# A change to a kernel

A Trainium2 kernel in raw Bass. Each change is traced through the code before it is run; then its result is given, and at the end why.

## The inputs

From the reference program:

~~~python
D_MODEL = 1024
BATCH = 1
SEQ = 128
DEPTH = 2
DEC_BATCH = 1
DEC_SEQ = 256
PAST_LEN = 128
GRID_W = 64
CHUNK = 128
Q_BLOCK = 128
EPS = 1e-6
H_SSD = 8
P_SSD = 64
D_SSD = H_SSD * P_SSD
G_SSD = 2
N_SSD = 64
CONV_W = 5
CONV_DIM = D_SSD + 2 * G_SSD * N_SSD
SSD_PROJ = D_SSD + CONV_DIM + 2 * H_SSD
H_RET = 4
DK_RET = 64
DV_RET = 64
D_RET = H_RET * DV_RET
RET_PROJ = 2 * H_RET * DK_RET + 2 * H_RET * DV_RET
H_MLA = 4
Q_RANK = 256
KV_RANK = 128
NOPE_DIM = 64
ROPE_DIM = 32
V_DIM = 64
D_MLA = H_MLA * V_DIM
MLA_PROJ = Q_RANK + KV_RANK + ROPE_DIM
ROPE_BASE = 10000.0
D_MIX = D_SSD + D_RET + D_MLA
D_IN = SSD_PROJ + RET_PROJ + MLA_PROJ
D_FF = -(-8 * D_MODEL // (3 * 256)) * 256
kernel_name = 'hybrid_ssd_retention_mla_diffusion_step'
~~~

The reference program's inputs, by name, type and shape:

~~~text
x_prompt: float32 [1, 128, 1024]
x_sample: float32 [1, 256, 1024]
c: float32 [1, 1024]
state_ssd: float32 [1, 2, 2, 8, 64, 64]
state_ret: float32 [1, 2, 2, 4, 64, 64]
cache_mla_ckv: float32 [1, 2, 128, 128]
cache_mla_krope: float32 [1, 2, 128, 32]
c_ctx: float32 [1024]
w_ada: float32 [2, 1024, 6144]
b_ada: float32 [2, 6144]
norm1_w: float32 [2, 1024]
w_in: float32 [2, 1024, 2736]
ssd_conv_w: float32 [2, 5, 768]
ssd_conv_b: float32 [2, 768]
ssd_dt_bias: float32 [2, 2, 8]
ssd_A_log: float32 [2, 2, 8]
ssd_D: float32 [2, 8]
ssd_norm_w: float32 [2, 512]
ret_decay_logit: float32 [2, 2, 4]
ret_gn_w: float32 [2, 256]
mla_q_norm_w: float32 [2, 256]
mla_w_uq: float32 [2, 256, 384]
mla_kv_norm_w: float32 [2, 128]
mla_w_ukv: float32 [2, 128, 512]
w_out: float32 [2, 1024, 1024]
norm2_w: float32 [2, 1024]
ffn_w1: float32 [2, 1024, 5632]
ffn_w2: float32 [2, 2816, 1024]
final_norm_w: float32 [1024]
~~~

## The kernel

This version passes the check below. Parts that the changes do not touch are left out, as marked.

~~~python
from contextlib import ExitStack
import numpy as np
import concourse.bass as bass
from concourse import mybir
F32 = mybir.dt.float32
F32R = mybir.dt.float32r
BF16 = mybir.dt.bfloat16
ALU = mybir.AluOpType
ACT = mybir.ActivationFunctionType
AX_X = mybir.AxisListType.X
P = 128
D = 1024
KD = D // P
DEPTH = 2
CTX, LAT = 128, 256
T = CTX + LAT
NCH = T // P
EPS = 1e-6
HS, HSG, NS = 8, 4, 64
HR, HM = 4, 4
RANKQ, RANKKV, ROPE, NOPE = 256, 128, 32, 64
DFF = 2816
KF = DFF // P
KH2 = KF // 2
SCALE = float(NOPE + ROPE) ** -0.5
CONVW = 5
PADT = T + 8
CONVT = T + 4
CS = (0, 132, 260)
LATC = CS[1]
BLK = KD * 2 * P
# ... lines 32 to 34 left out
NB = N_WIN + N_WOUT + N_F1 + N_F2
PART_TILES = 8
TURNS = 5
CW = 32
ADA_BESIDE = {1: (0, 1), 2: (2, 3), 3: (4, 5), 4: (6, 7)}
def ada_order():
    turns = [(0, 1)]
    for layer in range(DEPTH):
        first = 6 * layer
        turns += [(first + 2,), (first + 3, first + 4)] + [(p,) for p in range(first + 5, min(first + 8, 6 * DEPTH))]
    return [(p, k) for turn in turns for k in range(KD) for p in turn]
assert DEPTH == 2
def columns(*widths):
    return np.concatenate([[0], np.cumsum(widths)]).tolist()
(C_N1, C_N2, C_CW, C_CB, C_SN, C_GN, C_QN, C_KN, C_DSK, C_DTB, C_ALOG, C_LGB, C_LGC, C_H0S, C_H0R, C_CKV, C_KR,
 C_UQ, C_UKV, SMALLW) = columns(KD, KD, CONVW * 6, 6, 4, 2, 2, 1, 4, 16, 16, 8, 4, 512, 256, P, P, 768, 512)
(K_ID, K_U, K_L, K_SU, K_SL, K_BD, K_ONE, K_PF, K_PB, K_IP, K_IB, K_COS, K_SIN, K_PERM, K_PC, K_EPS, K_BADA, K_FN,
 K_COND, K_SEL, CONSTW) = columns(*[P] * 11, LAT, LAT, NOPE + ROPE, 2, 1, DEPTH * 48, KD, 2 * KD, HS)
U_RQ, U_RK, U_RV, U_MQ, U_CKV, U_KR, U_Z, U_G = 0, 2, 4, 6, 8, 9, 10, 14
KR0 = NOPE
CUMR = (0, 64, 96)
DVE_STEPS = 74
RSTD = 6
SUMS = KD - 2
ATT = [(c, h) for c in range(NCH) for h in range(HM)]
NATT = len(ATT)
def program(nc, x_d, const_d, small_d, win_d, wdt_d, wout_d, wf1_d, wf2_d, wada_d, y_d, sssd_d, sret_d, ckv_d, kr_d):
    with ExitStack() as ctx:
        def sb(name, shape, dt=F32, stack=ctx):
            return stack.enter_context(nc.sbuf_tensor(name, shape, dt))
        def sem(name):
            return ctx.enter_context(nc.semaphore(name))
# ... lines 67 to 137 left out
        rexp_ready = sem("rexp_ready")
# ... lines 139 to 141 left out
        rvt_ready = sem("rvt_ready")
        rst_ps = sem("rst_ps")
# ... lines 144 to 146 left out
        qr_ready = sem("qr_ready")
        ry_ps = sem("ry_ps")
# ... lines 149 to 152 left out
        ck_ready = sem("ck_ready")
# ... lines 154 to 182 left out
        stored = sem("stored")
# ... lines 184 to 190 left out
        small = sb("small", [P, SMALLW])
# ... lines 192 to 199 left out
        ps = ctx.enter_context(nc.psum_tensor("ps", [P, 8, 512], F32))
# ... lines 201 to 205 left out
        with ExitStack() as region:
# ... lines 207 to 212 left out
            expa = sb("expa", [P, 16], F32, region)
            lg = sb("lg", [P, 12], F32, region)
            cum = sb("cum", [P, 2, NCH, HS], F32, region)
            tedt = sb("tedt", [P, 2, NCH, HS], F32, region)
            cd = sb("cd", [P, HS], F32, region)
            late = sb("late", [P, 512], F32, region)[:]
            hr = sb("hr", [P, 2, 2, 64], F32, region)
            sout = sb("sout", [P, 2, 256], F32, region)
            rout = sb("rout", [P, 2, 2, 64], F32, region)
            att = sb("att", [P, 4, NATT], F32, region)
            ter = sb("ter", [P, 2, HR], F32, region)
            cdr = sb("cdr", [P, 4], F32, region)
            with ExitStack() as part:
                v = sb("v", [P, 6, CONVT], F32, part)
                xt = sb("xt", [P, NCH, 512], F32, part)
                amat = sb("amat", [P, 2, HSG, P], F32, part)
                ew = sb("ew", [P, 2, HSG, P], F32, part)
                stm = sb("stm", [P, 2, 2, P], F32, part)
# ... lines 231 to 234 left out
                cumt = sb("cumt", [P, 2 * T], BF16, part)
                vte = [a[:, d].rearrange("p h i -> p (h i)") for a in (ew, amat) for d in range(2)]
            lat = slice(LATC + 2, LATC + 2 + LAT)
            rmt = [upad[:, 2 * d:2 * d + 2, lat].rearrange("p o (m i) -> p o m i", m=2) for d in range(2)]
            rm = upad[:, 4:6, lat].rearrange("p o (m i) -> p o m i", m=2)
            rq = [upad[:, 2 * d:2 * d + 2, 2:2 + CTX] for d in range(2)]
            kvt, qr = xt, ew[:, :, 0:2, :]
            rp = ew[:, :, 2:4, :]
            vtr = [stm[:, b].rearrange("p g i -> p (g i)") for b in range(2)]
            ry, ry2 = (xt[:].rearrange("p c n -> p (c n)")[:, b * 2 * T:(b + 1) * 2 * T]
                       .rearrange("p (m t) -> p m t", m=2) for b in range(2))
            with ExitStack() as part:
                kh = sb("kh", [P, HM, 512], F32, part)
                sb("attention_gap", [P, 6 * CONVT + NCH * 512 - HM * 512], F32, part)
                ck = sb("ck", [P, 512], F32, part)
                kr = sb("kr", [P, 512], F32, part)
                vm = sb("vm", [P, 4, 256], F32, part)
                rt = sb("rt", [P, 2, LAT], F32, part)
                qh = sb("qh", [P, HM, T], F32, part)
            pr, pt = (adas[:, b, 0:2 * T].rearrange("p (b t) -> p b t", b=2) for b in range(2))
        enter = (small[:, C_H0S:C_H0S + 512], late)
        halves = (slice(0, 64), slice(64, P))
        cum_rows = ps[:, 6:8, :].rearrange("p b t -> p (b t)")[:, 0:2 * T]
        def cc(k, n=P):
            return const[:, k:k + n]
        def sc(k, n=1):
            return small[:, k:k + n]
        def spread(ap, n, shape):
            return ap.unsqueeze(len(shape)).to_broadcast([P, *shape[1:], n])
        def over(ap, n):
            return ap.unsqueeze(1).to_broadcast([ap.shape[0], n, ap.shape[1]])
        ident, ones = cc(K_ID), cc(K_ONE)
        tri = (cc(K_U), cc(K_L))
        after = (cc(K_SL), cc(K_SU))
        eps = cc(K_EPS, 1)
        STATE_JOBS = ((0, 0), (0, 1), (1, 0), (2, 1))
        def beside_ffn(L, j):
            i = nc.s_assert_within(j + L * 2 + (N_F1 // 2 - 4), 1, N_F1 // 2 - 2,
                                   skip_runtime_bounds_check_because="the last layer does one iteration")
            p = nc.s_assert_within(j + L * 6 + 5, 5, 6 * DEPTH - 1,
                                   skip_runtime_bounds_check_because="the last layer does one iteration")
            return i, p, j + L * TURNS + 3
        block = ctx.enter_context(nc.Block())
        @block.sync
        def _(sp):
            def load_ada(p, k, w=1):
                for half in range(w):
                    b = k * w + half
                    sp.wait_ge(ada_used, p * KD + b + 1)
                    sp.dma_start(adas[:, b % 4, :], wada_d[p * KD + b]).then_inc(ada_in[b % 4], 16)
            def load_w(L, n, j, dst, src):
                sp.wait_ge(w_split, L * NB + n + 1)
                sp.dma_start(dst, src).then_inc(stage_in[j], 16)
            sp.dma_start(const[:], const_d).then_inc(const_in, 16)
            sp.dma_start(x[:], x_d).then_inc(x_in, 16)
            with sp.Fori(0, DEPTH) as L:
                load_w(L, 0, 0, stage[:, 0, 0:P], wdt_d[L])
                load_w(L, 1, 1, stage[:, 1, :], win_d[L * (N_WIN - 1)])
                sp.wait_ge(rstd_ready, L * RSTD + 1)
                sp.dma_start(small[:], small_d[L]).then_inc(small_in, 16)
                for n in range(2, N_WIN):
                    load_w(L, n, n % 2, stage[:, n % 2, :], win_d[L * (N_WIN - 1) + (n - 1)])
                    for k in ADA_BESIDE.get(n - 1, ()):
                        load_ada(L * 6 + 2, k)
                    if n == 8:
                        sp.wait_ge(ssd_state, L * 3 + 1)
                        sp.dma_start(sssd_d[L], sout[:].rearrange("p a b -> p (a b)")).then_inc(stored, 16)
                for i in range(2):
                    load_w(L, N_WIN + i, i, stage[:, i, :], wout_d[L * N_WOUT + i])
                for k in range(KD):
                    load_ada(L * 6 + 3, k, 2)
                sp.wait_ge(ret_state, L * 4 + 2)
                sp.dma_start(sret_d[L], rout[:].rearrange("p a b c -> p (a b c)")).then_inc(stored, 16)
                sp.wait_ge(ck_ready, L * 3 + 3)
                sp.dma_start(ckv_d[L], ck[:, 0:CTX]).then_inc(stored, 16)
                sp.dma_start(kr_d[L], u[KR0:KR0 + ROPE, U_KR, 0:CTX]).then_inc(stored, 16)
                for i in range(2, N_WOUT):
                    load_w(L, N_WIN + i, i % 2, stage[:, i % 2, :], wout_d[L * N_WOUT + i])
                for j in range(2):
                    load_w(L, j + N_WIN + N_WOUT, j, stage[:, j, :], wf1_d[L * N_F1 + j])
                def load_up(i):
                    for j in range(2):
                        load_w(L, i * 2 + (j + N_WIN + N_WOUT), j, stage[:, j, :], wf1_d[L * N_F1 + i * 2 + j])
                with sp.Fori(1, L * 2 + (N_F1 // 2 - 4)) as i:
                    load_up(i)
                with sp.Fori(0, 3 - L * 2) as t:
                    i, p, turn = beside_ffn(L, t)
                    load_up(i)
                    sp.wait_ge(rstd_ready, L * RSTD + 7)
                    for k in range(KD):
                        load_ada(p, k)
# ... lines 326 to 330 left out
            for k in range(0, KD, 2):
                sp.wait_ge(y_ready, k + 2)
                sp.dma_start(y_d[:, k:k + 2, :], sq[:, k:k + 2, :]).then_inc(stored, 16)
            sp.wait_ge(stored, 16 * (4 * DEPTH + KD // 2))
        @block.tensor
        def _(pe):
            mm, tp = nc.tensor.matmul, nc.tensor.transpose
            def split_mm(out, lhs, rhs, k, n):
                (ah, al), (bh, bl) = lhs, rhs
                mm(out, ah, bh, start=(k == 0), stop=False)
                mm(out, ah, bl, start=False, stop=False)
                return mm(out, al, bh, start=False, stop=(k == n - 1))
            def wtile(j, t):
                return whi[:, j, t * P:(t + 1) * P], wlo[:, j, t * P:(t + 1) * P]
            def hk(k, a=0, b=T):
                return h_hi[:, k, a:b], h_lo[:, k, a:b]
            def w_ready(L, n):
                pe.wait_ge(w_split, L * NB + n + 3)
            def wide_block(L, n, j):
                w_ready(L, n)
                for s in range(2):
                    for k in range(KD):
                        last = split_mm(ps[:, 2 * j + s, 0:T], wtile(j, 2 * k + s), hk(k), k, KD)
                last.then_inc(w_used, 1)
            def ada_block(p, k, w=1, first=False):
                for half in range(w):
                    b = k * w + half
                    src = adaf[:, b // 4, b % 4] if first and b < 12 else adas[:, b % 4]
                    if not first:
                        pe.wait_ge(ada_in[b % 4], p * 32 + 16 * (b // 4) - 32)
                    elif b % 4 == 0:
                        pe.wait_ge(ada_in[b // 4], 16)
                    for j in range(4):
                        last = mm(ps[j * CW:(j + 1) * CW, 4, half * 256:half * 256 + 256], cond[:, k, :],
                                  src[:, j * 256:(j + 1) * 256], start=(b == 0), stop=(b == w * KD - 1))
                    last.then_inc(ada_used, 1)
            def ada_turn(turn, w=1, bank=4):
                pe.wait_ge(ada_out, turn + 1)
                for i in range(2 * w):
                    last = tp(ps[:, bank, i * P:(i + 1) * P], adac[:, i * P:(i + 1) * P], ident)
                last.then_inc(ada_tr, 1)
            def add_square(first, k):
                pe.wait_ge(sq_ready, first + (k + 1))
                return mm(ps[:, 7, 0:T], ones, sq[:, k, :], start=(k == 0), stop=(k == KD - 1))
            def sum_squares(summed, total, squared, newest):
                pe.wait_ge(sq_summed, summed)
                mm(ps[:, 7, 0:T], ones, total, start=True, stop=False)
                pe.wait_ge(sq_ready, squared)
                mm(ps[:, 7, 0:T], ones, newest, start=False, stop=True).then_inc(ms_ready, 1)
# ... lines 380 to 388 left out
            with pe.Fori(0, DEPTH) as L:
# ... lines 390 to 399 left out
                def win_block(n):
                    if n == 2:
                        pe.wait_ge(dt_taken, L + 1)
                    if n >= 3:
                        pe.wait_ge(u_ready, L * (N_WIN - 1) + n - 2)
                    wide_block(L, n, n % 2)
                    for k in ADA_BESIDE.get(n, ()):
                        ada_block(L * 6 + 2, k)
# ... lines 408 to 434 left out
                def turn_values(c, bank):
                    for t in range(4):
                        last = tp(ps[:, bank, t * P:t * P + P], v[:, t, CS[c]:CS[c] + P], ident)
                    last.then_inc(tr_ps, 1)
# ... lines 439 to 504 left out
                def mean_square(n, tiles):
                    pe.wait_ge(gsq_ready, L * 4 + n)
                    for m, src in enumerate(tiles):
                        last = mm(ps[:, 7, 0:T], ones, src, start=(m == 0), stop=(m == len(tiles) - 1))
                    last.then_inc(ms_ready, 1)
                for s, (c, d) in enumerate(STATE_JOBS):
                    pe.wait_ge(kv_ready, L * 3 + max(c + 1, min(s + 1, 2)))
                    pe.wait_ge(rvt_ready, L * 4 + s + 1)
                    if s >= 2:
                        pe.wait_ge(ret_state, L * 4 + s - 1)
                    for r in range(HR):
                        o = (r % 2) * 64
                        last = mm(ps[o:o + 64, 5 + s % 2, (r // 2) * 64:(r // 2) * 64 + 64],
                                  kvt[:, c, r * 64:r * 64 + 64], vtr[s % 2][:, r * 64:r * 64 + 64], start=True, stop=True)
                    last.then_inc(rst_ps, 1)
                pe.wait_ge(ssd_y, L * 3 + 3)
                ada_block(L * 6 + 3, 0, 2)
                ada_block(L * 6 + 3, 1, 2)
                pe.wait_ge(ret_state, L * 4 + 4)
                pe.wait_ge(u_ready, L * (N_WIN - 1) + N_WIN - 1)
                for c in range(NCH):
# ... lines 526 to 533 left out
                        pe.wait_ge(rstd_ready, L * RSTD + 2 + c)
                    mean_square(c + 1, ([gsq[:, m, :] for m in range(4)], [gsq[:, m, :] for m in range(2)],
                                        [gsq[:, 2, :]])[c])
                    ada_block(L * 6 + 3, 2 + c, 2)
                    pe.wait_ge(rprob_ready, L * 3 + c + 1)
                    if c:
                        pe.wait_ge(qr_ready, L * 4 + 2 * c)
                    for r in range(HR):
                        rows = slice((r % 2) * 64, (r % 2) * 64 + 64)
                        m = r // 2
                        out = ps[rows, m, c * P:c * P + P]
                        last = mm(out, kvt[:, c, 256 + r * 64:320 + r * 64], rp[:, r % 2, r // 2, :], start=True, stop=(c == 0))
                        if c:
                            for d in range(2):
                                if (c, d) in ((1, 0), (2, 1)):
                                    st = small[rows, C_H0R + d * 128 + m * 64:C_H0R + d * 128 + m * 64 + 64]
                                else:
                                    st = hr[rows, d, m, :]
                                last = mm(out, st, qr[rows, d, m, :], start=False, stop=(d == 1))
                    last.then_inc(ry_ps, 1)
                hrow = slice(0, NOPE + ROPE)
                perm = const[hrow, K_PERM:K_PERM + NOPE + ROPE]
                mm(ps[hrow, 5, 0:LAT], perm, u[hrow, U_KR, CTX:T], start=True, stop=True).then_inc(krot_ps, 1)
                pe.wait_ge(ry_taken, L + 1)
                for m in range(2):
# ... lines 559 to 606 left out
                def wout_tile(half, m, bank):
                    n = N_WIN + 2 * half + m // 4
                    if m % 4 == 0:
                        w_ready(L, n)
                    for k in range(KW2):
                        last = split_mm(ps[:, bank, 0:T], wtile(n % 2, (m % 4) * KW2 + k), hk(half * KW2 + k), k, KW2)
                    last.then_inc(w_used if m % 4 == 3 else wo_ps, 1)
                def keys(c):
                    return (0, 1) if c == 0 else (CTX, 3)
# ... lines 616 to 658 left out
                def ffn_up(i, j):
                    pe.wait_ge(hid_ready, L * N_F1 + i * 2 + (j + 1))
                    wide_block(L, i * 2 + (j + N_WIN + N_WOUT), j)
# ... lines 662 to 684 left out
                def ffn_down(i, m, first=False):
                    pe.wait_ge(x_ready, L * 24 + i * 2 + (2 * KD + m))
                    for j in range(2):
                        if first and j:
                            pe.wait_ge(hid_lo_ready, L * KF + KF)
                        w_ready(L, i * 4 + (2 * m + j + N_WIN + N_WOUT + N_F1))
                        for t in range(KH2):
                            k = j * KH2 + t
                            last = split_mm(ps[:, m, 0:T], wtile(j, t), (hid_hi[:, k, :], hid_lo[:, k, :]), k, KF)
                        last.then_inc(w_used, 1)
# ... lines 695 to 702 left out
        def _(act):
            f = nc.scalar.activation
            def split_hi(L, n, j, width=BLK):
                act.wait_ge(w_used, L * NB + n + 1)
                act.wait_ge(stage_in[j], in_stage(L, n))
                f(whi[:, j, 0:width], stage[:, j, 0:width], ACT.Copy).then_inc(w_hi, 1)
            def in_stage(L, n):
                if isinstance(n, tuple):
                    i, k = n
                    return L * (16 * NB // 2) + i * 16 + 16 * (k // 2 + 1)
                return L * (16 * NB // 2) + 16 * (n // 2 + 1)
            def split_hi_at(L, i, k, j, width=BLK):
                act.wait_ge(w_used, L * NB + i * 2 + (k + 1))
                act.wait_ge(stage_in[j], in_stage(L, (i, k)))
                f(whi[:, j, 0:width], stage[:, j, 0:width], ACT.Copy).then_inc(w_hi, 1)
            def rstd(val, src, width, inv):
                act.wait_ge(ms_ready, val)
                act.wait_ge(rstd_ready, val)
                y = ny[:, 0:width, :]
                f(y, src, ACT.Ln, bias=eps, scale=inv).then_inc(ln_ready, 1)
                act.wait_ge(ln_ready, val)
                f(y, y, ACT.Exp, scale=-0.5).then_inc(y0_ready, 1)
            def square(k):
                f(sq[:, k, :], x[:, k, :], ACT.Square).then_inc(sq_ready, 1)
# ... lines 727 to 741 left out
            def ffn_tile(L, i, j, width):
                act.wait_ge(w_used, L * NB + i * 2 + (j + N_WIN + N_WOUT + 3))
                act.wait_ge(hid_ready, L * N_F1 + i * 2 + (j + 1))
                f(ny[:, j, :], ps[:, 2 * j, 0:T], ACT.Silu).then_inc(silu_ready, 1)
                split_hi_at(L, i, N_WIN + N_WOUT + j + 2, j, width)
                act.wait_ge(hid_ready, L * N_F1 + i * 2 + (j + 3))
                f(hid_hi[:, bass.ds(i * 2 + j, 1), :], nt[:, j:j + 1, :], ACT.Copy).then_inc(hid_hi_ready, 1)
            def mix_high(L, k, src):
                if k < 6:
                    act.wait_ge(mix_src, L * 6 + k + 1)
                f(h_hi[:, k, :], src, ACT.Copy).then_inc(mix_hi, 1)
            def use_exp_and_ln():
                nc.scalar.preload_act_table_set("natural_log_exp_and_others")
# ... lines 755 to 764 left out
            with act.Fori(0, DEPTH) as L:
# ... lines 766 to 771 left out
                def silu_channels(t):
                    act.wait_ge(conv_ready, L * 6 + t + 1)
                    f(v[:, t, :], v[:, t, :], ACT.Silu, bias=sc(C_CB + t)).then_inc(v_ready, 1)
# ... lines 775 to 797 left out
                f(cum[:].rearrange("p d c h -> p (d c h)"), ps[:, 5, 0:48], ACT.Copy).then_inc(cum_ready, 1)
                f(tedt[:].rearrange("p d c h -> p (d c h)"), ps[:, 5, 48:96], ACT.Exp).then_inc(cum_ready, 1)
                f(cd[:], ps[:, 5, 96:96 + HS], ACT.Exp).then_inc(cum_ready, 1)
                act.wait_ge(cumt_ps, L + 1)
                f(cumt[:], cum_rows, ACT.Copy).then_inc(cumt_hi, 1)
# ... lines 803 to 806 left out
                for g in range(2):
                    rows = slice(g * 64, g * 64 + 64)
                    for half in range(2):
                        f(cstack[half * 64:half * 64 + 64, g, :], v[rows, 5, CS[1]:CS[1] + LAT], ACT.Copy).then_inc(cc_ready, 1)
                win_out(4)
                for c in range(2):
                    act.wait_ge(tr_ps, L * 4 + c + 1)
                    f(xt[:, c, :], ps[:, 6 + c, :], ACT.Copy).then_inc(tr_ready, 1)
                act.wait_ge(tr_ps, L * 4 + 3)
                f(bt[:].rearrange("p c n -> p (c n)"), ps[:, 5, P:P + T], ACT.Copy).then_inc(tr_ready, 1)
                act.wait_ge(tr_ps, L * 4 + 4)
                f(xt[:, 2, :], ps[:, 0, :], ACT.Copy).then_inc(tr_ready, 1)
                win_out(5)
                for c in range(NCH):
                    for g in range(2):
                        q = 2 * c + g
                        if c:
                            act.wait_ge(row_ps, L * 6 + q + 1)
                            act.wait_ge(y_ps, L * 6 + q)
                            for d in range(2):
                                half = slice(d * 64, d * 64 + 64)
                                f(ec[half, g].rearrange("p h i -> p (h i)"), ps[half, 5 + d, :], ACT.Exp).then_inc(ec_ready, 1)
                        act.wait_ge(seg_ready, L * 6 + q + 1)
                        w = ew[:, q % 2].rearrange("p h i -> p (h i)")
                        f(w, w, ACT.Exp).then_inc(e_ready, 1)
                        if q == 5:
                            for cr in range(NCH - 1):
                                act.wait_ge(kv_ps, L * 3 + cr + 1)
                                f(kvt[:, cr, :], ps[:, 5 + cr, :], ACT.Copy).then_inc(kv_ready, 1)
                        win_out(6 + q)
                        if q == 5:
                            act.wait_ge(y_ps, L * 6 + 6)
                            act.wait_ge(kv_ps, L * 3 + NCH)
                            f(kvt[:, NCH - 1, :], ps[:, 5 + NCH - 1, :], ACT.Copy).then_inc(kv_ready, 1)
                        if q == 0:
                            for d in range(2):
                                for r in range(HR):
                                    f(rmt[d][:, r % 2, r // 2, :], cc((K_PF, K_PB)[d]), ACT.Exp,
                                      scale=lg[:, d * HR + r:d * HR + r + 1])
                                for m in range(2):
                                    f(rq[d][:, m, :], cc((K_IP, K_IB)[d]), ACT.Exp,
                                      scale=lg[:, 8 + 2 * m + d:9 + 2 * m + d])
                                f(ter[:, d, :], lg[:, d * HR:d * HR + HR], ACT.Exp, scale=cc(K_PC + d, 1))
                            f(cdr[:], lg[:, 8:12], ACT.Exp, scale=float(P)).then_inc(rexp_ready, 1)
                act.wait_ge(u_ready, L * (N_WIN - 1) + N_WIN - 1)
                f(u[:, U_Z:U_Z + 6, :], u[:, U_Z:U_Z + 6, :], ACT.Silu).then_inc(gates_ready, 1)
                use_exp_and_ln()
                act.wait_ge(ssd_gated, L * 2 + 2)
                f(gsq[:], u[:, U_Z:U_Z + 4, :], ACT.Square).then_inc(gsq_ready, 1)
                rrow = slice(KR0, KR0 + ROPE)
                f(ck[:, P:2 * P], sc(C_CKV, P), ACT.Copy).then_inc(ck_ready, 1)
                f(kr[rrow, 0:CTX], u[rrow, U_KR, 0:CTX], ACT.Copy).then_inc(kr_ready, 1)
                f(kr[rrow, CTX:2 * P], small[rrow, C_KR:C_KR + P], ACT.Copy).then_inc(kr_ready, 1)
                split_hi(L, N_WIN + 1, 1)
                rstd(L * RSTD + 2, ps[:, 7:8, 0:T], 1, 1.0 / (HS * 64))
# ... lines 862 to 878 left out
                for kt in range(4):
                    act.wait_ge(vm_ps, L * 4 + kt + 1)
                    f(vm[:, kt, :], ps[:, 2 if kt % 2 else 7, 0:256], ACT.Copy).then_inc(vm_ready, 1)
                for i in range(NATT + 2):
                    if i < NATT:
# ... lines 884 to 920 left out
                def down_split(i, m):
                    for j in range(2):
                        k = 2 * m + j + N_WIN + N_WOUT + N_F1
                        act.wait_ge(w_used, L * NB + i * 4 + (k + 3))
                        act.wait_ge(stage_in[j], L * (16 * NB // 2) + i * 32 + 16 * (k // 2 + 2))
                        f(whi[:, j, 0:F2BLK], stage[:, j, 0:F2BLK], ACT.Copy).then_inc(w_hi, 1)
                def down_square(i, m, first=False):
                    act.wait_ge(x_ready, L * 24 + i * 2 + (m + 2 + 2 * KD))
                    if not first:
                        act.wait_ge(sq_summed, L * 12 + i * 2 + (m + SUMS - 1))
                    f(nv[:, m, :], x[:, bass.ds(i * 2 + m, 1), :].rearrange("p o t -> p (o t)"), ACT.Square)\
                        .then_inc(sq_ready, 1)
# ... lines 933 to 945 left out
        def _(dve):
            steps = [0]
            tt, ts, stt = nc.vector.tensor_tensor, nc.vector.tensor_scalar, nc.vector.scalar_tensor_tensor
            def step(L, ins):
                steps[0] += 1
                ins.then_inc(dve_step, 1)
                dve.wait_ge(dve_step, (0 if L is None else L * DVE_STEPS) + steps[0])
            def split_lo(L, n, j, width=BLK):
                if isinstance(n, tuple):
                    dve.wait_ge(w_hi, L * NB + n[0] * 2 + (n[1] + 1))
                else:
                    dve.wait_ge(w_hi, L * NB + (n + 1))
                tt(wlo[:, j, 0:width], stage[:, j, 0:width], whi[:, j, 0:width].bitcast(F32), ALU.subtract)\
                    .then_inc(w_split, 1)
            def ada_rows(p, w=1):
                dve.wait_ge(ada_used, p * KD + w * KD + 4)
                nc.vector.tensor_copy(adac[:, 0:w * 256], ps[:, 4, 0:w * 256]).then_inc(ada_out, 1)
            def ada_mod(turn, p, w=1, bank=4):
                dve.wait_ge(ada_tr, turn + 1)
                for half in range(w):
                    for st in range(2):
                        t0 = (p + half) * PART_TILES
                        last = nc.vector.tensor_tensor(
                            mod[:, bass.ds(t0, PART_TILES), st].rearrange("p (j i) -> p j i", j=4),
                            ps[:, bank, half * 256:half * 256 + 256].rearrange("p (i j w) -> p j i w", i=2, j=4)[:, :, :, st],
                            const[:, bass.ds(t0 + K_BADA, PART_TILES)].rearrange("p (j i) -> p j i", j=4), ALU.add)
                last.then_inc(mod_ready, 1)
            def rstd(L, val, src, width, inv):
                n, y, t = nv[:, 0:width, :], ny[:, 0:width, :], nt[:, 0:width, :]
                dve.wait_ge(ln_ready, val)
                ts(n, src, -0.5 * inv, -0.5 * EPS, ALU.mult, ALU.add)
                dve.wait_ge(y0_ready, val)
                step(L, tt(t, y, y, ALU.mult))
                step(L, tt(t, t, n, ALU.mult))
                stt(n, t, 1.5, y, ALU.add, ALU.mult).then_inc(rstd_ready, 1)
                dve.wait_ge(rstd_ready, val + 1)
            def normed(L, half):
                def scaled(k):
                    tt(sq[:, k, :], x[:, k, :], nv[:, 0, :], ALU.mult).then_inc(xn_ready, 1)
# ... lines 985 to 998 left out
            def mix_low(L, k, src):
                dve.wait_ge(mix_hi, L * KD + k + 1)
                tt(h_lo[:, k, :], src, h_hi[:, k, :].bitcast(F32), ALU.subtract).then_inc(mix_ready, 1)
            def residual(L, bank, m, gate):
                for s, (t0, t1) in enumerate(((0, CTX), (CTX, T))):
                    xm = x[:, m:m + 1, t0:t1] if isinstance(m, int) else x[:, bass.ds(m, 1), t0:t1]
                    gm = modl[:, gate + m, s:s + 1] if isinstance(m, int) else modl[:, bass.ds(m + gate, 1), s]
                    last = stt(xm, ps[:, bank:bank + 1, t0:t1], gm, xm, ALU.mult, ALU.add)
                last.then_inc(x_ready, 1)
            def wout_residual(L, half, m, bank):
                if m % 4 == 3:
                    dve.wait_ge(w_used, L * NB + N_WIN + 2 * half + m // 4 + 3)
                else:
                    dve.wait_ge(wo_ps, L * 12 + half * 6 + m // 4 * 3 + m % 4 + 1)
                residual(L, bank, m, 16)
            def mixer_gates(L):
                dve.wait_ge(mod_ready, L * TURNS + 3)
                nc.vector.tensor_copy(modl[:, 16:24, :], mod[:, base(L, 16), :]).then_inc(gate1_ready, 1)
                dve.wait_ge(gate1_ready, L + 1)
            def base(L, k):
                return bass.ds(L * 48 + k, 8)
# ... lines 1020 to 1031 left out
            with dve.Fori(0, DEPTH) as L:
# ... lines 1033 to 1105 left out
                for d, half in enumerate(halves):
                    tt(enter[1 - d][half], enter[1 - d][half], ps[half, 7, :], ALU.add).then_inc(ssd_state, 1)
                split_lo(L, 7, 1)
                ada_rows(L * 6 + 2)
                def skip(c):
                    dve.wait_ge(y_ps, L * 6 + 2 * c + 2)
                    for m in range(4):
                        vin = v[:, m, CS[c]:CS[c] + P]
                        last = stt(vin, vin, sc(C_DSK + m), ps[:, 4, m * P:m * P + P], ALU.mult, ALU.add)
                    last.then_inc(ssd_y, 1)
                for c in range(NCH):
                    for g in range(2):
# ... lines 1118 to 1121 left out
                        for d in range(2):
                            tt(stm[:, d, g, :], ps[:, 7, 0:P], tri[d], ALU.mult).then_inc(stm_ready, 1)
                        dve.wait_ge(row_ps, L * 6 + q + 1)
                        if q >= 2:
# ... lines 1126 to 1145 left out
                        dve.wait_ge(amat_ready, L * 6 + q + 1)
                        tt(ew[:, q % 2], ew[:, q % 2], amat[:, q % 2], ALU.mult).then_inc(prob_ready, 1)
                        if q < 5:
                            split_lo(L, 8 + q, q % 2)
                        if q == 4:
                            dve.wait_ge(rexp_ready, L + 1)
                            for d in range(2):
                                for o in range(2):
                                    last = stt(rmt[d][:, o], rmt[d][:, o], 0.125, over(tri[d], 2), ALU.mult, ALU.mult)
                            step(L, last)
                            tt(rm, rmt[0], rmt[1], ALU.add).then_inc(rmat_ready, 1)
                            ts(ter[:], ter[:], 0.125, None, ALU.mult).then_inc(rmat_ready, 1)
                skip(NCH - 1)
                def ret_end(s):
                    c, d = STATE_JOBS[s]
                    dve.wait_ge(rst_ps, L * 4 + s + 1)
                    bank = ps[:, 5 + s % 2, 0:128].rearrange("p (m n) -> p m n", m=2)
                    if s < 2:
                        last = nc.vector.tensor_copy(rout[:, d], bank)
                    else:
                        for m in range(2):
                            last = stt(hr[:, d, m, :], sc(C_H0R + d * 128 + m * 64, 64), cdr[:, 2 * m + d:2 * m + d + 1],
                                       bank[:, m, :], ALU.mult, ALU.add)
                    last.then_inc(ret_state, 1)
                def ret_probs(c):
                    dve.wait_ge(rscore_ps, L * 3 + c + 1)
                    if c:
                        dve.wait_ge(ry_ps, L * 3 + c)
                    tt(rp[:], ps[:, 2:4, 0:256].rearrange("p o (m i) -> p o m i", m=2), rm, ALU.mult)\
                        .then_inc(rprob_ready, 1)
# ... lines 1176 to 1188 left out
                for m in range(4):
                    z = u[:, U_Z + m, :]
                    stt(z, z, sc(C_SN + m), nv[:, 0, :], ALU.mult, ALU.mult).then_inc(mix_src, 1)
                ret_probs(1)
                dve.wait_ge(mix_src, L * 6 + 4)
                rstd(L, L * RSTD + 3, ps[:, 7:8, 0:T], 1, 1.0 / RANKQ)
                for m in range(2):
                    q = u[:, U_MQ + m, :]
                    stt(q, q, sc(C_QN + m), nv[:, 0, :], ALU.mult, ALU.mult).then_inc(qn_ready, 1)
                ret_probs(2)
                for m in range(4):
                    mix_low(L, m, u[:, U_Z + m, :])
                dve.wait_ge(qn_ready, L * 2 + 2)
                dve.wait_ge(ry_ps, L * 3 + 3)
                nc.vector.tensor_copy(ry[:], ps[:, 0:2, 0:T]).then_inc(ry_taken, 1)
                rstd(L, L * RSTD + 4, ps[:, 7:8, 0:T], 1, 1.0 / RANKKV)
                for k0, t0, t1 in ((0, 0, CTX), (2 * P, CTX, T)):
# ... lines 1206 to 1213 left out
                step(L, tt(kr[rrow, 256:512], u[rrow, U_KR, CTX:T], cos, ALU.mult))
                tt(kr[rrow, 256:512], kr[rrow, 256:512], rt[rrow, 0, :], ALU.add).then_inc(kr_ready, 1)
                dve.wait_ge(kr_ready, L * 3 + 3)
                nc.vector.tensor_copy(kh[rrow, :, :], over(kr[rrow, :], HM)).then_inc(kh_rope, 1)
                mixer_gates(L)
                for hp in range(2):
# ... lines 1220 to 1267 left out
                def ffn_tile(i, j, width):
                    dve.wait_ge(silu_ready, L * N_F1 + i * 2 + (j + 1))
                    tt(nt[:, j, :], ny[:, j, :], ps[:, 2 * j + 1, 0:T], ALU.mult).then_inc(hid_ready, 1)
                    split_lo(L, (i, N_WIN + N_WOUT + j + 2), j, width)
                    dve.wait_ge(hid_hi_ready, L * N_F1 + i * 2 + (j + 1))
                    hk = bass.ds(i * 2 + j, 1)
                    tt(hid_lo[:, hk, :], nt[:, j:j + 1, :], hid_hi[:, hk, :].bitcast(F32), ALU.subtract)\
                        .then_inc(hid_lo_ready, 1)
# ... lines 1276 to 1289 left out
                def ffn_out(i, m, more):
                    for j in range(2):
                        k = 2 * m + j + N_WIN + N_WOUT + N_F1
                        if m == 0 or more:
                            dve.wait_ge(w_hi, L * NB + i * 4 + (k + 3))
                            tt(wlo[:, j, 0:F2BLK], stage[:, j, 0:F2BLK], whi[:, j, 0:F2BLK].bitcast(F32),
                               ALU.subtract).then_inc(w_split, 1)
                    dve.wait_ge(w_used, L * NB + i * 4 + (2 * m + 1 + N_WIN + N_WOUT + N_F1 + 3))
                    residual(L, m, i * 2 + m, 40)
# ... lines 1299 to 1306 left out
            for k in range(KD):
                stt(sq[:, k, :], x[:, k, :], cc(K_FN + k, 1), nv[:, 0, :], ALU.mult, ALU.mult).then_inc(y_ready, 1)
        @block.gpsimd
        def _(pool):
            g = nc.gpsimd
            dtv = dts[:, 0:48].rearrange("p (c d h) -> p c d h", c=NCH, d=2)
            def split_lo(L, n, j):
                pool.wait_ge(w_split, L * NB + n + 2)
                pool.wait_ge(w_hi, L * NB + n + 1)
                g.tensor_tensor(wlo[:, j, :], stage[:, j, :], whi[:, j, :].bitcast(F32), ALU.subtract)\
                    .then_inc(w_split, 1)
            with pool.Fori(0, DEPTH) as L:
                for n in (1, 2, 4, 5):
                    split_lo(L, n, n % 2)
                g.tensor_copy(late, small[:, C_H0S:C_H0S + 512]).then_inc(h0_copied, 1)
                pool.wait_ge(tedt_ready, L * 2 + 2)
                pool.wait_ge(tr_ready, L * 4 + 4)
                h8 = "p (h n) -> p h n"
                for s, (c, d) in enumerate(STATE_JOBS):
                    g.tensor_tensor(vte[s].rearrange(h8, h=HS), xt[:, c, :].rearrange(h8, h=HS),
                                    spread(tedt[:, d, c, :], 64, [P, HS]), ALU.mult).then_inc(vte_ready, 1)
                pool.wait_ge(st_ps, L * 4 + 4)
                back = nt[:].rearrange("p a t -> p (a t)")[:, 0:HSG * P].rearrange("p (h i) -> p h i", h=HSG)
                for c in range(NCH):
                    for gr in range(2):
                        q = 2 * c + gr
                        pool.wait_ge(stm_ready, L * 12 + 2 * q + 2)
                        if q >= 2:
                            pool.wait_ge(prob_ready, L * 6 + q - 1)
                        if q:
                            pool.wait_ge(amat_ready, L * 6 + q)
                        for d, out in enumerate((amat[:, q % 2], back)):
                            g.tensor_tensor(out, over(stm[:, d, gr, :], HSG),
                                            spread(dtv[:, c, d, gr * HSG:gr * HSG + HSG], P, [P, HSG]), ALU.mult)\
                                .then_inc(scaled, 1)
                        pool.wait_ge(scaled, L * 12 + 2 * q + 2)
                        g.tensor_tensor(amat[:, q % 2], amat[:, q % 2], back, ALU.add).then_inc(amat_ready, 1)
                pool.wait_ge(rmat_ready, L * 2 + 2)
                pool.wait_ge(amat_ready, L * 6 + 6)
                for s, (c, d) in enumerate(STATE_JOBS):
                    pool.wait_ge(kv_ready, L * 3 + c + 1)
                    if s >= 2:
                        pool.wait_ge(rst_ps, L * 4 + s - 1)
                    g.tensor_tensor(vtr[s % 2].rearrange(h8, h=HR), kvt[:, c, 256:512].rearrange(h8, h=HR),
                                    spread(ter[:, d, :], 64, [P, HR]), ALU.mult).then_inc(rvt_ready, 1)
                pool.wait_ge(y_ps, L * 6 + 6)
                for c in range(1, NCH):
                    if c > 1:
                        pool.wait_ge(ry_ps, L * 3 + c)
                    for d in range(2):
                        g.tensor_tensor(qr[:, d], u[:, U_RQ:U_RQ + 2, c * P:c * P + P], rq[d], ALU.mult)\
                            .then_inc(qr_ready, 1)
                for k in range(1, KD - 1):
                    pool.wait_ge(sq_ready, L * 16 + KD + k + 1)
                    if k > 1:
                        pool.wait_ge(sq_summed, L * 12 + k - 1)
                    g.tensor_tensor(sq[:, 0, :], sq[:, 0, :], sq[:, k, :], ALU.add).then_inc(sq_summed, 1)
                split_lo(L, N_WIN + 5, 1)
                for k in range(1, KD - 1):
                    pool.wait_ge(sq_ready, L * 16 + 2 * KD + k + 1)
                    if k > 1:
                        pool.wait_ge(sq_summed, L * 12 + SUMS + k - 1)
                    g.tensor_tensor(ny[:, 1, :], nv[:, 0, :] if k == 1 else ny[:, 1, :], nv[:, k % 2, :], ALU.add)\
                        .then_inc(sq_summed, 1)
# ... lines 1371 to 1386 left out
    half = ROPE // 2
# ... lines 1388 to 1405 left out
OUTS = [(P, KD, T), (DEPTH, P, 512), (DEPTH, P, 256), (DEPTH, P, CTX), (DEPTH, ROPE, CTX)]
def kernel(x_prompt, x_sample, c, state_ssd, state_ret, cache_mla_ckv, cache_mla_krope, c_ctx, w_ada, b_ada, norm1_w,
# ... lines 1408 to 1413 left out
    arr = np.asarray
    def tiles(a):
        a = arr(a)
        return np.moveaxis(a.reshape(*a.shape[:-1], -1, P), -1, -2)
    def blocks(a, width):
        a = arr(a)
        k, m = a.shape[1] // P, a.shape[2] // width
        return a.reshape(n, k, P, m, width).transpose(0, 3, 2, 1, 4).reshape(n, m, P, k * width)
    def everywhere(a):
        a = arr(a).reshape(n, 1, -1)
        return np.broadcast_to(a, (n, P, a.shape[2]))
    def by_rows(a):
        a = np.moveaxis(arr(a).reshape(n, -1, arr(a).shape[-1] // 2, 2), 1, 2)
        a = np.moveaxis(a, 3, 1).reshape(n, 2, -1)
        return np.repeat(a, 64, axis=1)
    xt = cat([arr(x_prompt)[0], arr(x_sample)[0]]).T.reshape(KD, P, T).transpose(1, 0, 2)
# ... lines 1430 to 1439 left out
    wf2 = arr(ffn_w2).reshape(n, 2, KH2, P, KD, P).transpose(0, 4, 1, 3, 2, 5).reshape(n * N_F2, P, F2BLK)
    wada = arr(w_ada).reshape(n, KD, P, 6, D).transpose(0, 3, 1, 2, 4).reshape(n * 6 * KD, P, D)
    wada = wada[[p * KD + k for p, k in ada_order()]]
    kr = np.zeros((n, P, P), np.float32)
    kr[:, KR0:KR0 + ROPE] = arr(cache_mla_krope)[0].transpose(0, 2, 1)
    h0s = arr(state_ssd)[0].transpose(0, 1, 3, 2, 4).reshape(n, P, 512)
    h0r = arr(state_ret)[0].reshape(n, 2, 2, 2, 64, 64).transpose(0, 3, 4, 1, 2, 5).reshape(n, P, 256)
    small = cat([
        tiles(norm1_w), tiles(norm2_w),
        tiles(ssd_conv_w).transpose(0, 2, 1, 3).reshape(n, P, -1), tiles(ssd_conv_b), tiles(ssd_norm_w),
        tiles(ret_gn_w), tiles(mla_q_norm_w), tiles(mla_kv_norm_w), by_rows(ssd_D),
        everywhere(ssd_dt_bias), everywhere(ssd_A_log), everywhere(ret_decay_logit), by_rows(ret_decay_logit),
        h0s, h0r, arr(cache_mla_ckv)[0].transpose(0, 2, 1), kr,
        arr(mla_w_uq).reshape(n, 2, P, 384).transpose(0, 2, 1, 3).reshape(n, P, 768), arr(mla_w_ukv)], axis=2)
# ... lines 1454 to 1458 left out
    for name, a in dict(x=xt, const=const, small=small, win=win, wdt=wdt, wout=wout, wf1=wf1, wf2=wf2,
# ... lines 1460 to 1462 left out
        args.append(nc.dram_tensor(f"{name}_dram", a.shape, mybir.dt.from_np(a.dtype), kind="ExternalInput").ap())
    for i, shape in enumerate(OUTS):
        args.append(nc.dram_tensor(f"out_{i}_dram", shape, F32, kind="ExternalOutput").ap())
    program(nc, *args)
    r = _run(nc, [arrays], core_ids=[0]).results[0]
    y, ss, sr, ckv, krope = (r[f"out_{i}_dram"] for i in range(len(OUTS)))
    y = y.transpose(2, 1, 0).reshape(T, D)
    ss = ss.reshape(n, 2, 64, HS, 64).transpose(0, 1, 3, 2, 4).reshape(1, n, 2, HS, 64, 64)
    sr = sr.reshape(n, 2, 64, 2, 2, 64).transpose(0, 3, 4, 1, 2, 5).reshape(1, n, 2, HR, 64, 64)
    return (np.ascontiguousarray(y[:CTX])[None], np.ascontiguousarray(y[CTX:])[None], np.ascontiguousarray(ss),
            np.ascontiguousarray(sr), np.ascontiguousarray(ckv.transpose(0, 2, 1))[None],
            np.ascontiguousarray(krope.transpose(0, 2, 1))[None])
~~~

## The check

Each version is built for the chip and then run in the instruction-level simulator with its race detector on. The run must end, and the outputs must be finite and agree with the reference within bounds. A version can fail by a data race, a semaphore race, a deadlock, NaN or inf, wrong values, a read of memory that it has not written, or a refusal by the build. The simulator fills memory that was never written with NaN and refuses most reads of bytes that still belong to an earlier tile.

## Change 1, to the kernel above

~~~diff
--- before.py
+++ after.py
@@ -53,7 +53,7 @@
 U_RQ, U_RK, U_RV, U_MQ, U_CKV, U_KR, U_Z, U_G = 0, 2, 4, 6, 8, 9, 10, 14
 KR0 = NOPE
 CUMR = (0, 64, 96)
-DVE_STEPS = 74
+DVE_STEPS = 76
 RSTD = 6
 SUMS = KD - 2
 ATT = [(c, h) for c in range(NCH) for h in range(HM)]
@@ -216,9 +216,9 @@
             tedt = sb("tedt", [P, 2, NCH, HS], F32, region)
             cd = sb("cd", [P, HS], F32, region)
             late = sb("late", [P, 512], F32, region)[:]
-            hr = sb("hr", [P, 2, 2, 64], F32, region)
+            late_r = sb("late_r", [P, 256], F32, region)
             sout = sb("sout", [P, 2, 256], F32, region)
-            rout = sb("rout", [P, 2, 2, 64], F32, region)
+            rout = sb("rout", [P, 256], F32, region)
             att = sb("att", [P, 4, NATT], F32, region)
             ter = sb("ter", [P, 2, HR], F32, region)
             cdr = sb("cdr", [P, 4], F32, region)
@@ -238,7 +238,7 @@
             rmt = [upad[:, 2 * d:2 * d + 2, lat].rearrange("p o (m i) -> p o m i", m=2) for d in range(2)]
             rm = upad[:, 4:6, lat].rearrange("p o (m i) -> p o m i", m=2)
             rq = [upad[:, 2 * d:2 * d + 2, 2:2 + CTX] for d in range(2)]
-            kvt, qr = xt, ew[:, :, 0:2, :]
+            kvt, qr = xt, (ew[:, :, 0:2, :], stm)
             rp = ew[:, :, 2:4, :]
             vtr = [stm[:, b].rearrange("p g i -> p (g i)") for b in range(2)]
             ry, ry2 = (xt[:].rearrange("p c n -> p (c n)")[:, b * 2 * T:(b + 1) * 2 * T]
@@ -253,6 +253,7 @@
                 qh = sb("qh", [P, HM, T], F32, part)
             pr, pt = (adas[:, b, 0:2 * T].rearrange("p (b t) -> p b t", b=2) for b in range(2))
         enter = (small[:, C_H0S:C_H0S + 512], late)
+        enter_r = (small[:, C_H0R:C_H0R + 256], late_r[:])
         halves = (slice(0, 64), slice(64, P))
         cum_rows = ps[:, 6:8, :].rearrange("p b t -> p (b t)")[:, 0:2 * T]
         def cc(k, n=P):
@@ -304,7 +305,7 @@
                 for k in range(KD):
                     load_ada(L * 6 + 3, k, 2)
                 sp.wait_ge(ret_state, L * 4 + 2)
-                sp.dma_start(sret_d[L], rout[:].rearrange("p a b c -> p (a b c)")).then_inc(stored, 16)
+                sp.dma_start(sret_d[L], rout[:]).then_inc(stored, 16)
                 sp.wait_ge(ck_ready, L * 3 + 3)
                 sp.dma_start(ckv_d[L], ck[:, 0:CTX]).then_inc(stored, 16)
                 sp.dma_start(kr_d[L], u[KR0:KR0 + ROPE, U_KR, 0:CTX]).then_inc(stored, 16)
@@ -513,8 +514,7 @@
                     if s >= 2:
                         pe.wait_ge(ret_state, L * 4 + s - 1)
                     for r in range(HR):
-                        o = (r % 2) * 64
-                        last = mm(ps[o:o + 64, 5 + s % 2, (r // 2) * 64:(r // 2) * 64 + 64],
+                        last = mm(ps[d * 64:d * 64 + 64, 5 + s % 2, r * 64:r * 64 + 64],
                                   kvt[:, c, r * 64:r * 64 + 64], vtr[s % 2][:, r * 64:r * 64 + 64], start=True, stop=True)
                     last.then_inc(rst_ps, 1)
                 pe.wait_ge(ssd_y, L * 3 + 3)
@@ -537,19 +537,15 @@
                     ada_block(L * 6 + 3, 2 + c, 2)
                     pe.wait_ge(rprob_ready, L * 3 + c + 1)
                     if c:
-                        pe.wait_ge(qr_ready, L * 4 + 2 * c)
-                    for r in range(HR):
-                        rows = slice((r % 2) * 64, (r % 2) * 64 + 64)
-                        m = r // 2
-                        out = ps[rows, m, c * P:c * P + P]
-                        last = mm(out, kvt[:, c, 256 + r * 64:320 + r * 64], rp[:, r % 2, r // 2, :], start=True, stop=(c == 0))
+                        pe.wait_ge(qr_ready, L * 8 + 4 * c)
+                    for m in range(2):
+                        outs = [(2 * m + o, ps[o * 64:o * 64 + 64, m, c * P:c * P + P]) for o in range(2)]
+                        for r, out in outs:
+                            last = mm(out, kvt[:, c, 256 + r * 64:320 + r * 64], rp[:, r % 2, r // 2, :], start=True,
+                                      stop=(c == 0))
                         if c:
-                            for d in range(2):
-                                if (c, d) in ((1, 0), (2, 1)):
-                                    st = small[rows, C_H0R + d * 128 + m * 64:C_H0R + d * 128 + m * 64 + 64]
-                                else:
-                                    st = hr[rows, d, m, :]
-                                last = mm(out, st, qr[rows, d, m, :], start=False, stop=(d == 1))
+                            for r, out in outs:
+                                last = mm(out, enter_r[c - 1][:, r * 64:r * 64 + 64], qr[c - 1][:, r // 2, r % 2, :], start=False, stop=True)
                     last.then_inc(ry_ps, 1)
                 hrow = slice(0, NOPE + ROPE)
                 perm = const[hrow, K_PERM:K_PERM + NOPE + ROPE]
@@ -847,7 +843,9 @@
                                     f(rq[d][:, m, :], cc((K_IP, K_IB)[d]), ACT.Exp,
                                       scale=lg[:, 8 + 2 * m + d:9 + 2 * m + d])
                                 f(ter[:, d, :], lg[:, d * HR:d * HR + HR], ACT.Exp, scale=cc(K_PC + d, 1))
-                            f(cdr[:], lg[:, 8:12], ACT.Exp, scale=float(P)).then_inc(rexp_ready, 1)
+                            for d, half in enumerate(halves):
+                                last = f(cdr[half], lg[half, d * HR:d * HR + HR], ACT.Exp, scale=float(P))
+                            last.then_inc(rexp_ready, 1)
                 act.wait_ge(u_ready, L * (N_WIN - 1) + N_WIN - 1)
                 f(u[:, U_Z:U_Z + 6, :], u[:, U_Z:U_Z + 6, :], ACT.Silu).then_inc(gates_ready, 1)
                 use_exp_and_ln()
@@ -1155,17 +1153,21 @@
                             step(L, last)
                             tt(rm, rmt[0], rmt[1], ALU.add).then_inc(rmat_ready, 1)
                             ts(ter[:], ter[:], 0.125, None, ALU.mult).then_inc(rmat_ready, 1)
+                            fwd, bwd = halves
+                            nc.vector.tensor_copy(late_r[bwd, :], enter_r[0][bwd])
+                            step(L, tt(late_r[fwd, :].rearrange(h8, h=HR), enter_r[0][fwd].rearrange(h8, h=HR),
+                                       cdr[fwd].unsqueeze(2).to_broadcast([64, HR, 64]), ALU.mult))
+                            step(L, tt(enter_r[0][bwd].rearrange(h8, h=HR), enter_r[0][bwd].rearrange(h8, h=HR),
+                                       cdr[bwd].unsqueeze(2).to_broadcast([64, HR, 64]), ALU.mult))
                 skip(NCH - 1)
                 def ret_end(s):
                     c, d = STATE_JOBS[s]
                     dve.wait_ge(rst_ps, L * 4 + s + 1)
-                    bank = ps[:, 5 + s % 2, 0:128].rearrange("p (m n) -> p m n", m=2)
+                    half = halves[d]
                     if s < 2:
-                        last = nc.vector.tensor_copy(rout[:, d], bank)
+                        last = nc.vector.tensor_copy(rout[half, :], ps[half, 5 + s % 2, 0:256])
                     else:
-                        for m in range(2):
-                            last = stt(hr[:, d, m, :], sc(C_H0R + d * 128 + m * 64, 64), cdr[:, 2 * m + d:2 * m + d + 1],
-                                       bank[:, m, :], ALU.mult, ALU.add)
+                        last = tt(enter_r[1 - d][half], enter_r[1 - d][half], ps[half, 5 + s % 2, 0:256], ALU.add)
                     last.then_inc(ret_state, 1)
                 def ret_probs(c):
                     dve.wait_ge(rscore_ps, L * 3 + c + 1)
@@ -1350,12 +1352,15 @@
                     g.tensor_tensor(vtr[s % 2].rearrange(h8, h=HR), kvt[:, c, 256:512].rearrange(h8, h=HR),
                                     spread(ter[:, d, :], 64, [P, HR]), ALU.mult).then_inc(rvt_ready, 1)
                 pool.wait_ge(y_ps, L * 6 + 6)
+                pool.wait_ge(rvt_ready, L * 4 + 4)
+                pool.wait_ge(rst_ps, L * 4 + 4)
                 for c in range(1, NCH):
-                    if c > 1:
-                        pool.wait_ge(ry_ps, L * 3 + c)
-                    for d in range(2):
-                        g.tensor_tensor(qr[:, d], u[:, U_RQ:U_RQ + 2, c * P:c * P + P], rq[d], ALU.mult)\
-                            .then_inc(qr_ready, 1)
+                    for o, rows in enumerate(halves):
+                        for d, half in enumerate(halves):
+                            if c + o + d > 1:
+                                pool.wait_ge(qr_ready, L * 8 + 4 * c - 4 + 2 * o + d)
+                            g.tensor_tensor(qr[c - 1][half, :, o, :], u[rows, U_RQ:U_RQ + 2, c * P:c * P + P], rq[d][rows],
+                                            ALU.mult).then_inc(qr_ready, 1)
                 for k in range(1, KD - 1):
                     pool.wait_ge(sq_ready, L * 16 + KD + k + 1)
                     if k > 1:
@@ -1443,7 +1448,7 @@
     kr = np.zeros((n, P, P), np.float32)
     kr[:, KR0:KR0 + ROPE] = arr(cache_mla_krope)[0].transpose(0, 2, 1)
     h0s = arr(state_ssd)[0].transpose(0, 1, 3, 2, 4).reshape(n, P, 512)
-    h0r = arr(state_ret)[0].reshape(n, 2, 2, 2, 64, 64).transpose(0, 3, 4, 1, 2, 5).reshape(n, P, 256)
+    h0r = arr(state_ret)[0].transpose(0, 1, 3, 2, 4).reshape(n, P, 256)
     small = cat([
         tiles(norm1_w), tiles(norm2_w),
         tiles(ssd_conv_w).transpose(0, 2, 1, 3).reshape(n, P, -1), tiles(ssd_conv_b), tiles(ssd_norm_w),
@@ -1468,7 +1473,7 @@
     y, ss, sr, ckv, krope = (r[f"out_{i}_dram"] for i in range(len(OUTS)))
     y = y.transpose(2, 1, 0).reshape(T, D)
     ss = ss.reshape(n, 2, 64, HS, 64).transpose(0, 1, 3, 2, 4).reshape(1, n, 2, HS, 64, 64)
-    sr = sr.reshape(n, 2, 64, 2, 2, 64).transpose(0, 3, 4, 1, 2, 5).reshape(1, n, 2, HR, 64, 64)
+    sr = sr.reshape(n, 2, 64, HR, 64).transpose(0, 1, 3, 2, 4).reshape(1, n, 2, HR, 64, 64)
     return (np.ascontiguousarray(y[:CTX])[None], np.ascontiguousarray(y[CTX:])[None], np.ascontiguousarray(ss),
             np.ascontiguousarray(sr), np.ascontiguousarray(ckv.transpose(0, 2, 1))[None],
             np.ascontiguousarray(krope.transpose(0, 2, 1))[None])
~~~

### Trace

1. Hunks in order.
 - `DVE_STEPS` goes from 74 to 76.
 - `hr` is dropped and `late_r` [P,256] added; `rout` becomes [P,256].
 - `qr` becomes a pair: the slice of `ew`, and all of `stm`.
 - `enter_r` names `small[:, C_H0R:C_H0R + 256]` and `late_r`.
 - The `sret_d` store takes `rout[:]`.
 - PE state jobs write rows `d * 64` onward of banks 5 and 6, 256 columns.
 - PE output matmuls in banks 0 and 1 contract over 128 rows (d, dk); the `qr_ready` wait becomes `L * 8 + 4 * c`.
 - ACT fills `cdr` by halves.
 - DVE adds one copy and two stepped multiplies at q = 4, and rewrites `ret_end`.
 - Pool writes `qr` in eight instructions per layer, with new waits; the wait on `ry_ps` goes.
 - The host layouts of `h0r` and `sr` change.

2. Space. `hr` held 2*2*64 = 256 floats and `late_r` holds 256; `rout` keeps 256. No allocation moves.

3. Step count. `step` waits for `L * DVE_STEPS + steps[0]`, with the count taken while the body is traced. The new block sits under `if q == 4`, which is reached once per layer (c = 2, g = 0), and holds two `step` calls. 74 + 2 = 76, so layer 1 waits start from the right base.

4. State layout. Host `h0r` goes from (n,2,HR,64,64) by `transpose(0, 1, 3, 2, 4)` to rows d*64+dk and columns r*64+dv. The PE job computes `kvt` (tokens x dk) transposed times `vtr` (tokens x dv), giving dk x dv at rows d*64 and columns r*64. It is the same layout. `rout` takes jobs 0 (d = 0) and 1 (d = 1) in their two halves, and the host reads `reshape(n, 2, 64, HR, 64).transpose(0, 1, 3, 2, 4)`. That is the inverse. The store waits for `ret_state` at L*4+2, hence for both halves.

5. Which state enters which chunk? `late_r[bwd]` copies the backward h0. `late_r[fwd]` is h0 times `cdr`, and job 2 (c = 1, d = 0) adds into `enter_r[1][fwd]`. So chunk 2 gets the forward state after chunk 1 and the backward h0. `enter_r[0][bwd]` is scaled in place, and job 3 (c = 2, d = 1) adds into it, so chunk 1 gets the forward h0 and the backward state after chunk 2. This matches the old choice `(c, d) in ((1, 0), (2, 1))` for raw h0.

6. Decay. Old `cdr` used the by-row columns 8 to 11. New `cdr[half]` uses `lg[half, d * HR:d * HR + HR]`, the columns that also give `ter` per head, built from `everywhere(ret_decay_logit)`. In half d column r is the decay of (d, r). The two ACTs carry one increment on the second; the Trainium skill's PSUM page says ScalarE queues are strict FIFO, so the first has finished too. DVE waits for `rexp_ready` at L+1 before reading `cdr`.

7. DVE order in the new block. Can the in-place multiply of `enter_r[0][bwd]` overtake the copy that reads it? Between them stands the `late_r[fwd]` multiply with its `step`; DVE is FIFO, and its wait follows the completion of an instruction behind the copy. `rstd` protects `n` in the same form, through a later `step`. The second multiply is stepped before `ret_end` reads it. Both SBUF inputs of each multiply start in one quadrant: `fwd` at 0, `bwd` at 64. `h8` in the DVE block would be defined in left-out lines; only the Pool definition is printed. No verdict is rested on it.

8. `small` is now written by DVE at C_H0R. Its readers are PE in the chunk loop, after `pe.wait_ge(ret_state, L * 4 + 4)`, and DVE itself. The next layer's load waits for `rstd_ready` at (L+1)*6+1, far behind DVE's wait `ry_ps` L*3+3, so both uses are over.

9. State PSUM. Job 0 writes bank 5 rows 0-63, job 1 bank 6 rows 64-127, job 2 bank 5, job 3 bank 6. Each matmul is `start=True, stop=True` over its own 64 columns; `start` clears bits and not data, so heads 0 to 2 survive head 3. Job 2 waits for `ret_state` L*4+1 (DVE has read bank 5), job 3 for L*4+2. ACT's reads of banks 5 and 6 are covered by the unchanged `kv_ready` wait.

10. Output PSUM. For bank m the two `start=True` matmuls open groups at rows 0-63 and 64-127, and only then do the accumulations come. Does the second start destroy the first group? The PSUM page limits the zero region to the 32-partition quadrants written, and these halves share none. `ada_block` also keeps four groups open in four quadrants of bank 4. Starting c = 1 clears bits over the finished c = 0 columns, but not their data. For c = 0 `stop` is set and no state is added.

11. Indices. Head r = 2m+o reads `qr[c - 1][:, r // 2, r % 2, :]`. Pool writes `qr[c - 1][half, :, o, :]` from `u[rows, U_RQ:U_RQ + 2, ...]` with `rq[d][rows]`: shapes 64 x 2 x 128 on all three. Rows o of tile m hold head 2m+o, and `rq` column 8+2m+d is by row. So row d*64+dk holds q of head r times the decay of d, as the contraction needs.

12. Pool operands. For o != d the inputs start at 64*o and the output at 64*d. An operand has its own start address, with one channel count for the instruction, per the SBUF page; both inputs share their start. The GPSIMD page says each core works on its native 16 partitions and does not state the case of a shifted output. The hazard it does state, Pool to Pool across cores, is met by a wait in front of each instruction.

13. Counts of `qr_ready`, layer 0: c = 1 waits none, 1, 2, 3; c = 2 waits 4, 5, 6, 7. In general `4 * c - 4 + 2 * o + d` is the number issued so far. The first of layer 1 waits none, and the next waits for 9. PE waits for 4 and 8, then 12 and 16. Eight increments per layer, from Pool only.

14. Buffer reuse. `qr[1]` is `stm`, which also holds `vtr`. Pool waits for `rvt_ready` L*4+4 and `rst_ps` L*4+4, so the `vtr` writes and all PE reads of them are over. `qr[0]` in `ew` follows `y_ps` L*6+6. The removed wait on `ry_ps` guarded one buffer used for c = 1 and then c = 2; there are now two buffers.

15. Does the second `part` overlay `stm` too soon? `kh` and the gap take 2048 + 1816 = 3864 floats, equal to `v` plus `xt`. `ck` and `kr` take the 1024 of `amat`, `vm` the 1024 of `ew`, and `rt` the 512 of `stm`. `rt` now lies on a buffer that PE reads until chunk 2. The printed DVE code waits for `ry_ps` L*3+3 before the left-out lines 1206 to 1213, where the printed neighbour reads `rt`. `vm` is filled after `vm_ps`, from matmuls behind the chunk loop. The overlay is ordered on the printed lines.

16. Deadlock? Pool's new wait for `rst_ps` needs PE job 3, which needs `ret_state` 2 and `rvt_ready` 4, both earlier than any `qr`. The calls of `ret_end` are left out, but `ret_end` waits only for `rst_ps`. No cycle appears.

17. Weighing: layouts, counts and groups agree. The riskiest new access is `qr[1]` written over `stm`, closed by `pool.wait_ge(rst_ps, L * 4 + 4)` in front and by `dve.wait_ge(ry_ps, L * 3 + 3)` behind. What remains open is the shifted Pool output and the unseen `h8`. The forecast is a pass.

Verdict before the run: it passes the check (chance of passing: 85 in 100).

### Result

The version passed the check. It also gave the right result on a Trainium2 chip.

## Why change 1 passed

A near version failed with a data race:

~~~text
RaceCondition: Single-core race (core 0)
WRITE(ck) without proper synchronization with prior op WRITE(amat) which is Pool instruction #39, but this WRITE is only synchronized with Pool instructions through #34.
Prior Instruction I-5697 :  PL TensorTensor wait:S[qr_ready]>=R[Pool_tmp_5694] out=[dt.float32@amat_set+128:[[1024, 64], [256, 2], [1, 128]]] in=[dt.float32@u_set+393344:[[6144, 64], [384, 2], [1, 128]], dt.float32@upad_set+150530:[[2352, 64], [392, 2], [1, 128]]] op=AluOpType.mult  update:S[qr_ready]++1
[cut]
~~~

From that version to this one:

~~~diff
--- before.py
+++ after.py
@@ -239,5 +239,5 @@
             rm = upad[:, 4:6, lat].rearrange("p o (m i) -> p o m i", m=2)
             rq = [upad[:, 2 * d:2 * d + 2, 2:2 + CTX] for d in range(2)]
-            kvt, qr = xt, amat
+            kvt, qr = xt, (ew[:, :, 0:2, :], stm)
             rp = ew[:, :, 2:4, :]
             vtr = [stm[:, b].rearrange("p g i -> p (g i)") for b in range(2)]
@@ -546,5 +546,5 @@
                         if c:
                             for r, out in outs:
-                                last = mm(out, enter_r[c - 1][:, r * 64:r * 64 + 64], qr[:, c - 1, r, :], start=False, stop=True)
+                                last = mm(out, enter_r[c - 1][:, r * 64:r * 64 + 64], qr[c - 1][:, r // 2, r % 2, :], start=False, stop=True)
                     last.then_inc(ry_ps, 1)
                 hrow = slice(0, NOPE + ROPE)
@@ -1354,9 +1354,11 @@
                 pool.wait_ge(y_ps, L * 6 + 6)
                 pool.wait_ge(rvt_ready, L * 4 + 4)
+                pool.wait_ge(rst_ps, L * 4 + 4)
                 for c in range(1, NCH):
                     for o, rows in enumerate(halves):
                         for d, half in enumerate(halves):
-                            pool.wait_ge(qr_ready, L * 8 + 4 * c - 4 + 2 * o + d)
-                            g.tensor_tensor(qr[half, c - 1, o:HR:2, :], u[rows, U_RQ:U_RQ + 2, c * P:c * P + P], rq[d][rows],
+                            if c + o + d > 1:
+                                pool.wait_ge(qr_ready, L * 8 + 4 * c - 4 + 2 * o + d)
+                            g.tensor_tensor(qr[c - 1][half, :, o, :], u[rows, U_RQ:U_RQ + 2, c * P:c * P + P], rq[d][rows],
                                             ALU.mult).then_inc(qr_ready, 1)
                 for k in range(1, KD - 1):
~~~

The riskiest choice is where the doubled `qr` lives, because the second `part` reuses the bytes of the first. By the printed sizes `ck` and `kr` fall on `amat`, `vm` on `ew` and `rt` on `stm`.

In the near version `qr` was `amat`. The named Pool write starts at element 128 of a partition with blocks of 128, so it is c = 1, o = 1, d = 0, and it covers elements 128 to 255 and 384 to 511. The likely partner is ACT's `f(ck[:, P:2 * P], sc(C_CKV, P), ACT.Copy)`. The message names only a write of `ck`. That copy comes early, and the message shows the write of `ck` ordered only through Pool #34, before #39.

The passing line `qr = xt, (ew[:, :, 0:2, :], stm)` moves both buffers off those bytes. `vm` is filled behind `act.wait_ge(vm_ps, L * 4 + kt + 1)`, and the writes in the left-out lines before the `rt` read stand after `dve.wait_ge(ry_ps, L * 3 + 3)`.

`stm` still holds `vtr`, so `pool.wait_ge(rst_ps, L * 4 + 4)` was added: it orders PE's reads of `vtr` before the second `qr`. Leaving that wait out was not run.

The deciding rule, from the message, is that two writes of the same bytes need an ordering.

The trace in hindsight. The forecast was right. Steps 14 and 15 decided it: they placed `qr` on `ew` and `stm`, and matched each overlay to its later writer. Recounted, 2048 + 1816 = 3864 = 2328 + 1536, and 1024, 1024 and 512 floats follow. Step 15 did not say that `ck` is written early by ACT, as the printed copy shows. The result settles the open doubts of steps 7 and 12: `h8` is defined on DVE, and the shifted Pool outputs gave right values, in the simulator and on the chip. Step 15 leaned on left-out lines for the `rt` writes and for the matmuls behind `vm_ps`, and step 16 on unprinted `ret_end` calls.

To carry over. When a buffer is moved onto storage that a later allocation overlays, find the first writer of the later name on every engine and check which wait orders it after the last access to the earlier one.
